# A change to a kernel

A Trainium2 kernel in Tile. Each change is traced through the code before it is run; then its result is given, and at the end why.

## The inputs

From the reference program:

~~~python
D_MODEL = 2048
BATCH = 1
SEQ = 256
DEPTH = 2
N_MIXERS = 2
N_CONV_LAYERS = (DEPTH + 1) // 2
N_RWKV_LAYERS = DEPTH // 2
CONV_WIDTH = 3
HEAD_SIZE = 64
N_HEADS = D_MODEL // HEAD_SIZE
D_DECAY_LORA = 96
D_AAA_LORA = 96
D_GATE_LORA = 256
D_FF = 5632
RMS_EPS = 1e-6
GN_EPS = 64e-5
L2_EPS = 1e-12
kernel_name = "hybrid_shortconv_rwkv7_convffn"
_first_inputs = setup_inputs
_narrow_inputs = setup_inputs
~~~

The reference program's inputs, by name, type and shape:

~~~text
x: float32 [1, 256, 2048]
norm_g: float32 [2, 4, 2048]
sc_w_in: float32 [1, 2048, 6144]
sc_conv: float32 [1, 3, 2048]
sc_w_out: float32 [1, 2048, 2048]
rw_mu: float32 [1, 6, 2048]
rw_wr: float32 [1, 2048, 2048]
rw_wk: float32 [1, 2048, 2048]
rw_wv: float32 [1, 2048, 2048]
rw_wo: float32 [1, 2048, 2048]
rw_w0: float32 [1, 2048]
rw_w1: float32 [1, 2048, 96]
rw_w2: float32 [1, 96, 2048]
rw_a0: float32 [1, 2048]
rw_a1: float32 [1, 2048, 96]
rw_a2: float32 [1, 96, 2048]
rw_g1: float32 [1, 2048, 256]
rw_g2: float32 [1, 256, 2048]
rw_kk: float32 [1, 2048]
rw_ka: float32 [1, 2048]
rw_rk: float32 [1, 32, 64]
rw_gn_g: float32 [1, 2048]
rw_gn_b: float32 [1, 2048]
ffn_w_up: float32 [2, 2048, 11264]
ffn_conv: float32 [2, 3, 11264]
ffn_conv_b: float32 [2, 11264]
ffn_w_down: float32 [2, 5632, 2048]
~~~

## The kernel

This version passes the check below. Parts that the changes do not touch are left out, as marked.

~~~python
from contextlib import ExitStack
from types import SimpleNamespace
import numpy as np
import concourse.bass as bass
import concourse.tile as tile
from concourse import mybir
from concourse._compat import with_exitstack
F32 = mybir.dt.float32
F32R = mybir.dt.float32r
F16 = mybir.dt.float16
AF = mybir.ActivationFunctionType
ALU = mybir.AluOpType
AX = mybir.AxisListType
PSUM = bass.MemoryType.PSUM
DRAM = bass.MemoryType.DRAM
P = 128
T = 256
NB = T // P
GC = 256
CH = 64
NCH = T // CH
HS = 64
RMS_EPS = 1e-6
GN_EPS = 64e-5
EM05 = 0.6065306597126334
LEVELS = (2, 4, 8, 16, 32)
NRES = 1024.0
C_ID = 0
C_MA = C_ID + P
C_MB = C_MA + P
C_LV = C_MB + P
C_M1 = C_LV + 64 * len(LEVELS)
C_I = C_M1 + 64
C_IND = C_I + 64
C_RST = C_IND + 2
C_N = C_RST + 2 * T
def constants():
    c = np.zeros((P, C_N), np.float32)
    c[:, C_ID:C_ID + P] = np.eye(P)
    r = np.arange(P)[:, None] % 64
    t = np.arange(64)[None, :]
    strict, incl = r < t, r <= t
    c[:, C_MA:C_MA + P] = np.concatenate([strict, incl], 1)
    c[:, C_MB:C_MB + P] = np.concatenate([incl, strict], 1)
    for i, m in enumerate(LEVELS):
        c[:, C_LV + 64 * i:C_LV + 64 * (i + 1)] = (r // (2 * m) == t // (2 * m)) & (r % (2 * m) >= m) & (t % (2 * m) < m)
# ... lines 47 to 49 left out
    c[64:, C_IND + 1] = 1
    c[:, C_RST:] = (np.arange(2 * T) % CH != 0)[None]
    return c
def vec_layout(D, FF):
    KT = D // P
    off, pos = {}, 0
    for name, n in [("sc", 3 * KT), ("mu", 6 * KT), ("w0", KT), ("a0", KT), ("kk", KT), ("ka", KT), ("rk", KT),
                    ("fc0", 3 * 2 * FF // P), ("fb0", 2 * FF // P), ("fc1", 3 * 2 * FF // P), ("fb1", 2 * FF // P)]:
        off[name] = pos
        pos += n
    return off, pos
@with_exitstack
def trunk(ctx: ExitStack, tc: tile.TileContext, x, ng, vec, cst, gnp, win, wout, up0, dn0, wl1, wv, wr, wk, wl2, wo,
          up1, dn1, out):
    nc = tc.nc
    D = x.shape[1]
    FF = dn0.shape[0] * P
    KT = D // P
    NG = D // GC
    NC5 = D // 512
    PAIRS = D // P
    VO, NV = vec_layout(D, FF)
    RAWW = min(2048, KT * GC)
    cpool = ctx.enter_context(tc.tile_pool(name="cpool", bufs=1))
    wraw = ctx.enter_context(tc.tile_pool(name="wraw", bufs=2))
    wspl = ctx.enter_context(tc.tile_pool(name="wspl", bufs=4))
    dram = ctx.enter_context(tc.tile_pool(name="dram", bufs=1, space=DRAM))
    vecs = cpool.tile([P, NV], F32, name="vecs")
    csts = cpool.tile([P, C_N], F32, name="csts")
    ident = csts[:, C_ID:C_ID + P]
    nhalf = cpool.tile([P, 8], F32, name="nhalf")
    nc.gpsimd.memset(nhalf, -0.5)
    def vcol(name, i):
        return vecs[:, VO[name] + i:VO[name] + i + 1]
    def load_w(src, pw):
        n = src.shape[-1]
        raw = wraw.tile([P, RAWW], F32, name="raw")
        nc.sync.dma_start(raw[:, :n], src)
        res = []
        for i in range(n // pw):
            hl = wspl.tile([P, 2, 1024], F32R, name="hl")
            s = raw[:, i * pw:(i + 1) * pw]
            nc.scalar.activation(hl[:, 0, :pw], s, AF.Copy)
            nc.vector.tensor_tensor(out=hl[:, 1, :pw], in0=s, in1=hl[:, 0, :pw].bitcast(F32), op=ALU.subtract)
            res.append(hl)
        return res
    def mm3(o, wh, wl, xh, xl, start, stop):
        nc.tensor.matmul(o, wh, xh, start=start, stop=False)
        nc.tensor.matmul(o, wh, xl, start=False, stop=False)
        nc.tensor.matmul(o, wl, xh, start=False, stop=stop)
    def split(hl_h, hl_l, src):
        nc.scalar.activation(hl_h, src, AF.Copy)
        nc.vector.tensor_tensor(out=hl_l, in0=src, in1=hl_h.bitcast(F32), op=ALU.subtract)
    def group_a(src, xs, ps):
        kt = 0
        for r in range(src.shape[-1] // RAWW):
            for hl in load_w(src[:, r * RAWW:(r + 1) * RAWW], 1024):
                for i in range(4):
                    for j in range(2):
                        c = i * GC + j * P
                        xh, xl = xs(kt, j)
                        mm3(ps[:, j, :T], hl[:, 0, c:c + P], hl[:, 1, c:c + P], xh, xl, kt == 0, kt == KT - 1)
                    kt += 1
    def proj_b(rows, get2, ppool, hpool):
        ps = [[ppool.tile([P, 512], F32, name="b") for _ in range(NC5)] for _ in range(NB)]
        nk = rows.shape[0]
        pw = min(1024, D)
        a = None
        for kt in range(nk):
            if kt % 2 == 0:
                src = get2(kt)
                a = hpool.tile([P, 2, 2, T], F32R, name="ahl")
                split(a[:, 0], a[:, 1], src)
            for pi, hl in enumerate(load_w(rows[kt], pw)):
                for blk in range(NB):
                    ah = a[:, 0, kt % 2, blk * P:(blk + 1) * P]
                    al = a[:, 1, kt % 2, blk * P:(blk + 1) * P]
                    for q in range(pw // 512):
                        o = ps[blk][pi * (pw // 512) + q]
                        mm3(o, ah, al, hl[:, 0, q * 512:(q + 1) * 512], hl[:, 1, q * 512:(q + 1) * 512],
                            kt == 0, kt == nk - 1)
        return ps
    def load_g(pool, i):
        g = pool.tile([P, D], F32, name="gb", bufs=2)
        nc.scalar.dma_start(g, ng[i:i + 1, :].partition_broadcast(P))
        return g
    def rstd(pool, acc):
        s = pool.tile([P, 1], F32, name="s")
        nc.vector.tensor_reduce(out=s, in_=acc, axis=AX.X, op=ALU.add)
        nc.vector.tensor_scalar(out=s, in0=s, scalar1=1.0, scalar2=RMS_EPS, op0=ALU.mult, op1=ALU.add)
        r = pool.tile([P, 1], F32, name="r")
        nc.gpsimd.tensor_tensor(out=r, in0=s, in1=nhalf[:, 0:1], op=ALU.pow)
        return r
    isd = float(D) ** -0.5
    def post(pool, ps, g, xres, blk):
        acc = pool.tile([P, NC5], F32, name="acc")
        us = []
        for n in range(NC5):
            sl = slice(n * 512, (n + 1) * 512)
            j = pool.tile([P, 512], F32, name="junk")
            nc.scalar.activation(j, ps[n], AF.Square, scale=isd, accum_out=acc[:, n:n + 1])
            u = pool.tile([P, 512], F32, name="u", bufs=2 * NC5)
            nc.vector.tensor_tensor(out=u, in0=ps[n], in1=g[:, sl], op=ALU.mult)
# ... lines 153 to 157 left out
    def pre(pool, ppool, g, xres, blk, evac):
        acc = pool.tile([P, NC5], F32, name="acc")
        for n in range(NC5):
            j = pool.tile([P, 512], F32, name="junk")
            nc.scalar.activation(j, xres[:, n * 512:(n + 1) * 512], AF.Square, scale=isd, accum_out=acc[:, n:n + 1])
        r = rstd(pool, acc)
        for n in range(NC5):
            sl = slice(n * 512, (n + 1) * 512)
            xn = pool.tile([P, 512], F32, name="xn")
            nc.vector.scalar_tensor_tensor(xn, xres[:, sl], r, g[:, sl], ALU.mult, ALU.mult)
            pt = ppool.tile([P, 4, P], F32, name="b")
            for i in range(4):
                nc.tensor.transpose(pt[:, i, :], xn[:, i * P:(i + 1) * P], ident)
            evac(pt, n * 4, blk)
    def evac_hl(xhl):
        def f(pt, kt0, blk):
            h = xhl[:, kt0:kt0 + 4, 0, blk * P:(blk + 1) * P]
            split(h, xhl[:, kt0:kt0 + 4, 1, blk * P:(blk + 1) * P], pt)
        return f
    def conv3(dst, ps, w, bias):
        if bias is None:
            nc.scalar.activation(dst, ps, AF.Identity, scale=w[2])
        else:
            nc.scalar.activation(dst, ps, AF.Identity, scale=w[2], bias=bias)
        nc.vector.scalar_tensor_tensor(dst[:, 1:], ps[:, :T - 1], w[1], dst[:, 1:], ALU.mult, ALU.add)
        nc.vector.scalar_tensor_tensor(dst[:, 2:], ps[:, :T - 2], w[0], dst[:, 2:], ALU.mult, ALU.add)
    def xsel(xhl):
        return lambda kt, j: (xhl[:, kt, 0, :], xhl[:, kt, 1, :])
    def conv_mixer(xhl, z, ppool, pool):
        for g in range(NG):
            cs = pool.tile([P, 2, T], F32, name="cs")
            hv = pool.tile([P, 2, T], F32, name="hv")
            y = pool.tile([P, 2, T], F32, name="y")
            for which in range(3):
                ps = ppool.tile([P, 2, 512], F32, name="a")
                group_a(win[3 * g + which], xsel(xhl), ps)
                if which == 0:
                    nc.scalar.activation(cs, ps[:, :, :T], AF.Copy)
                elif which == 1:
                    nc.vector.tensor_tensor(out=hv, in0=ps[:, :, :T], in1=cs, op=ALU.mult)
                    for j in range(2):
                        f = 2 * g + j
                        conv3(y[:, j], hv[:, j], [vcol("sc", t * KT + f) for t in range(3)], None)
                else:
                    nc.vector.tensor_tensor(out=z[:, 2 * g:2 * g + 2, :], in0=ps[:, :, :T], in1=y, op=ALU.mult)
    def ffn_up(xhl, ups, hid, fc, fb, ppool, pool):
        NF = FF // P
        for g in range(FF // GC):
            gate = pool.tile([P, 2, T], F32, name="gate")
            upv = pool.tile([P, 2, T], F32, name="upv")
            for which, dst in ((0, gate), (1, upv)):
                ps = ppool.tile([P, 2, 512], F32, name="a")
                group_a(ups[2 * g + which], xsel(xhl), ps)
                for j in range(2):
                    f = which * NF + 2 * g + j
                    conv3(dst[:, j], ps[:, j, :T], [vcol(fc, t * 2 * NF + f) for t in range(3)], vcol(fb, f))
                if which == 0:
                    nc.scalar.activation(gate, gate, AF.Silu)
            nc.vector.tensor_tensor(out=hid[:, 2 * g:2 * g + 2, :], in0=gate, in1=upv, op=ALU.mult)
    def rwkv(xT, ctx2):
        scr = SimpleNamespace(
            r=dram.tile([KT, P, T], F32, name="scr_r"),
            v=dram.tile([2, T, PAIRS * HS], F32, name="scr_v"),
            z=dram.tile([KT, P, T], F32, name="scr_z"))
        base = ctx2.enter_context(tc.tile_pool(name="rbase", bufs=1, side="right"))
        xv = base.tile([P, KT, 2, T], F32R, name="xkv")
        lhid = base.tile([P, 4, 2, T], F32R, name="lhid")
        hb = base.tile([P, 2, KT], F32, name="hb")
        hka = base.tile([P, 2, KT], F32, name="hka")
        i16 = base.tile([P, 64], F16, name="i16")
# ... lines 228 to 233 left out
        with tc.tile_pool(name="rvar", bufs=2) as vp, tc.tile_pool(name="rps", bufs=4, space=PSUM, reuse_waits="tile") as ppool:
            xx = vp.tile([P, KT, T], F32, name="xx", bufs=1)
# ... lines 236 to 238 left out
            def variant(m, k4, dst):
                xm = vp.tile([P, 4, T], F32, name="xm")
                for i in range(4):
                    kt = k4 + i
                    nc.vector.scalar_tensor_tensor(xm[:, i], xx[:, kt], vcol("mu", m * KT + kt), xT[:, kt, 1:T + 1],
                                                   ALU.mult, ALU.add)
                split(dst[:, :, 0, :], dst[:, :, 1, :], xm)
            for k4 in range(0, KT, 4):
                variant(3, k4, xv[:, k4:k4 + 4])
            for n in range(NC5):
                ps = ppool.tile([P, 2, 512], F32, name="a")
                kt = 0
                for r in range(KT * 512 // RAWW):
                    for hl in load_w(wv[n][:, r * RAWW:(r + 1) * RAWW], 1024):
                        for i in range(2):
                            for blk in range(NB):
                                mm3(ps[:, blk, :], xv[:, kt, 0, blk * P:(blk + 1) * P], xv[:, kt, 1, blk * P:(blk + 1) * P],
                                    hl[:, 0, i * 512:(i + 1) * 512], hl[:, 1, i * 512:(i + 1) * 512], kt == 0, kt == KT - 1)
                            kt += 1
                for blk in range(NB):
                    ve = vp.tile([P, 512], F32, name="ve")
                    nc.scalar.activation(ve, ps[:, blk, :], AF.Copy)
                    w = PAIRS * HS
                    for c0 in range(0, 512, min(512, w)):
                        col = n * 512 + c0
                        cw = min(512, w)
                        nc.scalar.dma_start(scr.v[col // w, blk * P:(blk + 1) * P, col % w:col % w + cw], ve[:, c0:c0 + cw])
            xr = vp.tile([P, KT, 2, T], F32R, name="xr", bufs=1)
            for k4 in range(0, KT, 4):
                variant(0, k4, xr[:, k4:k4 + 4])
            for g in range(NG):
                ps = ppool.tile([P, 2, 512], F32, name="a")
                group_a(wr[g], xsel(xr), ps)
                re = vp.tile([P, 2, T], F32, name="re")
                nc.scalar.activation(re, ps[:, :, :T], AF.Copy)
                nc.scalar.dma_start(scr.r[2 * g:2 * g + 2].rearrange("f p t -> p f t"), re)
            for which, ms in ((0, (1, 4)), (1, (5, 5))):
                ps = ppool.tile([P, 2, 512], F32, name="a")
                vts = {}
                def xs(kt, j):
                    m = ms[j]
                    if (kt // 4, m) not in vts:
                        vt = vp.tile([P, 4, 2, T], F32R, name=f"xl{j}", bufs=1)
                        variant(m, kt - kt % 4, vt)
                        vts[(kt // 4, m)] = vt
                    vt = vts[(kt // 4, m)]
                    return vt[:, kt % 4, 0, :], vt[:, kt % 4, 1, :]
                group_a(wl1[which], xs, ps)
                hf = vp.tile([P, 2, T], F32, name="hf")
                if which == 0:
                    nc.scalar.activation(hf[:, 0], ps[:, 0, :T], AF.Tanh)
                    nc.scalar.activation(hf[:, 1], ps[:, 1, :T], AF.Copy)
                else:
                    nc.scalar.activation(hf, ps[:, :, :T], AF.Tanh, scale=0.5)
                    nc.vector.tensor_scalar(out=hf, in0=hf, scalar1=0.5, scalar2=0.5, op0=ALU.mult, op1=ALU.add)
                split(lhid[:, 2 * which:2 * which + 2, 0, :], lhid[:, 2 * which:2 * which + 2, 1, :], hf)
            for k4 in range(0, KT, 4):
                variant(2, k4, xv[:, k4:k4 + 4])
        return scr, xv, lhid, hb, hka, i16
    def rwkv_heads(scr, xk, lhid, hb, hka, i16):
        with tc.tile_pool(name="kfm", bufs=1) as fm, tc.tile_pool(name="kx", bufs=2) as kx, \
                tc.tile_pool(name="kps", bufs=2, space=PSUM, reuse_waits="tile") as pa:
            def grp(a):
                return a.rearrange("p a (c t) -> p (a c) t", t=CH)
            def stage0(g, st):
                hl = load_w(wl2[g][:, :2 * GC], 2 * GC)[0]
                st.tw = kx.tile([P, 2, T], F32, name="tw")
                st.ta = kx.tile([P, 2, T], F32, name="ta")
                for which, dst in ((0, st.tw), (1, st.ta)):
                    ps = pa.tile([P, 2, T], F32, name="tl")
                    for j in range(2):
                        c = which * GC + j * P
                        mm3(ps[:, j], hl[:, 0, c:c + P], hl[:, 1, c:c + P], lhid[:, which, 0, :], lhid[:, which, 1, :],
                            True, True)
                        nc.scalar.activation(dst[:, j], ps[:, j], AF.Tanh, scale=0.5,
                                             bias=hb[:, which, 2 * g + j:2 * g + j + 1])
                    yield
                ps = pa.tile([P, 2, 512], F32, name="big", bufs=1)
                kt = 0
                for r in range(KT * GC // RAWW):
                    for hl in load_w(wk[g][:, r * RAWW:(r + 1) * RAWW], 1024):
                        for i in range(4):
                            for j in range(2):
                                c = i * GC + j * P
                                mm3(ps[:, j, :T], hl[:, 0, c:c + P], hl[:, 1, c:c + P], xk[:, kt, 0, :], xk[:, kt, 1, :],
                                    kt == 0, kt == KT - 1)
                            kt += 1
                            yield
                st.kr = kx.tile([P, 2, T], F32, name="kr")
                nc.scalar.activation(st.kr, ps[:, :, :T], AF.Copy)
                yield
            def stage1(g, st):
                tw, ta, kr = st.tw, st.ta, st.kr
                rr = fm.tile([P, 2, T], F32, name="rr")
                nc.gpsimd.dma_start(rr, scr.r[2 * g:2 * g + 2].rearrange("f p t -> p f t"))
                nc.vector.tensor_scalar(out=tw, in0=tw, scalar1=-0.5 * EM05, scalar2=-0.5 * EM05, op0=ALU.mult, op1=ALU.add)
                cc = fm.tile([P, 2, T], F32, name="cc")
                nc.vector.tensor_tensor_scan(cc.rearrange("p a t -> p (a t)"), csts[:, C_RST:C_RST + 2 * T],
                                             tw.rearrange("p a t -> p (a t)"), 0.0, ALU.mult, ALU.add)
                Pt = fm.tile([P, 8, CH + 1], F32, name="Pt")
                nc.gpsimd.memset(Pt[:, :, 0:1], 1.0)
                nc.scalar.activation(Pt[:, :, 1:], grp(cc), AF.Exp)
                pinv = fm.tile([P, 2, T], F32, name="pinv")
                nc.scalar.activation(pinv, cc, AF.Exp, scale=-1.0)
                st.pc = kx.tile([P, 2, NCH], F32, name="pc", bufs=3)
                nc.gpsimd.tensor_copy(st.pc.rearrange("p a c -> p (a c)"), Pt[:, :, CH])
                kf = fm.tile([P, 2, T], F32, name="kf")
                for j in range(2):
                    f = 2 * g + j
                    nc.scalar.activation(kf[:, j], ta[:, j], AF.Identity, scale=hka[:, 0, f:f + 1], bias=hka[:, 1, f:f + 1])
                nc.vector.scalar_tensor_tensor(ta, ta, 1.0, pinv, ALU.add, ALU.mult)
                nc.vector.tensor_tensor(out=kf, in0=kf, in1=pinv, op=ALU.mult)
                yield
                BK = fm.tile([P, 8, 3, CH], F32, name="BK")
                st.BK = BK
                kk = fm.tile([P, 2, T], F32, name="kk")
                sq = fm.tile([P, 2, T], F32, name="sq")
                for j in range(2):
                    nc.scalar.activation(kk[:, j], kr[:, j], AF.Identity, scale=vcol("kk", 2 * g + j))
                nc.scalar.activation(sq, kk, AF.Square)
                nc.vector.tensor_tensor(out=BK.rearrange("p (a c) s t -> p a c s t", a=2)[:, :, :, 1, :],
                                        in0=kr.rearrange("p a (c t) -> p a c t", t=CH),
                                        in1=kf.rearrange("p a (c t) -> p a c t", t=CH), op=ALU.mult)
                yield
                pss = pa.tile([P, 512], F32, name="tl")
                for j in range(2):
# ... lines 365 to 368 left out
                ri = fm.tile([P, 8], F32, name="ri")
                nc.vector.tensor_scalar(out=ri, in0=pss[:, 0:8], scalar1=1e-24, scalar2=None, op0=ALU.max)
                nc.gpsimd.tensor_tensor(out=ri, in0=ri, in1=nhalf, op=ALU.pow)
                prb = pa.tile([P, 512], F32, name="tl")
                rx = fm.tile([P, 8, 64], F32, name="rx")
                nc.scalar.activation(rx, ri.unsqueeze(2).broadcast_to([P, 8, 64]), AF.Copy)
                for j in range(2):
                    for b in range(NB):
                        i = 2 * j + b
                        nc.tensor.matmul(prb[:, i * P:(i + 1) * P], rx[:, 2 * i:2 * i + 2, :].rearrange("p a b -> p (a b)"),
                                         ident, start=True, stop=True)
                yield
                nc.vector.scalar_tensor_tensor(kk.rearrange("p a t -> p (a t)"), kk.rearrange("p a t -> p (a t)"), -1.0,
                                               prb, ALU.mult, ALU.mult)
                nc.vector.scalar_tensor_tensor(BK[:, :, 0, :], grp(ta), -0.5, grp(kk), ALU.mult, ALU.mult)
                nc.gpsimd.tensor_copy(BK[:, :, 2, :], BK[:, :, 0, :])
                FA = kx.tile([P, 2, 8, P], F32, name="FA")
                st.FA = FA
                for s, lo in ((0, 0), (1, 64)):
                    R = slice(lo, lo + 64)
                    ca, cr = (0, 64) if s == 0 else (64, 0)
                    nc.vector.tensor_tensor(out=FA[R, s, :, ca:ca + 64], in0=grp(kk)[R], in1=Pt[R, :, 0:CH], op=ALU.mult)
                    nc.vector.tensor_tensor(out=FA[R, s, :, cr:cr + 64], in0=grp(rr)[R], in1=Pt[R, :, 1:CH + 1], op=ALU.mult)
                yield
                rk = fm.tile([P, 8, CH], F32, name="rk")
                for s, lo in ((0, 0), (1, 64)):
                    R = slice(lo, lo + 64)
                    cr = 64 if s == 0 else 0
                    nc.gpsimd.tensor_tensor(out=rk[R], in0=FA[R, s, :, cr:cr + 64], in1=BK[R, :, 1, :], op=ALU.mult)
                pb = pa.tile([P, 512], F32, name="tl")
# ... lines 399 to 405 left out
                st.bon = kx.tile([P, NCH, 2], F32, name="bon", bufs=3)
                nc.vector.tensor_copy(st.bon.rearrange("p c a -> p (c a)"), pb[:, 0:8])
                yield
                LM = kx.tile([P, 8, P], F32, name="LM")
# ... lines 410 to 412 left out
                for a in range(2):
                    q = slice(a * NCH, (a + 1) * NCH)
                    pA = pa.tile([P, NCH, P], F32, name="tl")
# ... lines 416 to 422 left out
                    pB = pa.tile([P, NCH, P], F32, name="tl")
# ... lines 424 to 433 left out
                st.BT = kx.tile([P, 2, 2, NCH - 1, CH], F32, name="BT")
                for s, lo in ((0, 0), (1, 64)):
                    pt = pa.tile([P, 512], F32, name="tl")
# ... lines 437 to 444 left out
            def stage2(g, st):
                LM = st.LM
                st.T1 = kx.tile([P, NCH, 2, 2, HS], F32, name="T1")
# ... lines 448 to 453 left out
                def mm16(ps, lhsT, rhs):
                    for i in range(8):
                        for lo in (0, 64):
                            R = slice(lo, lo + 64)
                            nc.tensor.matmul(ps[R, i, :], lhsT[R, i, :], rhs(R, i), start=True, stop=True)
                def bc(col):
                    return csts[:, col:col + 64].unsqueeze(1).broadcast_to([P, 8, 64])
                LT = fm.tile([P, 8, CH], F16, name="LT")
                nc.scalar.activation(LT, LM[:, :, 0:64], AF.Copy)
                W = fm.tile([P, 8, CH], F16, name="W", bufs=2)
                nc.gpsimd.tensor_tensor(out=W, in0=LM[:, :, 0:64], in1=bc(C_M1), op=ALU.mult)
                nc.gpsimd.tensor_tensor(out=W, in0=W, in1=bc(C_I), op=ALU.add)
                ps = pa.tile([P, 8, CH], F32, name="inv")
                mm16(ps, W, lambda R, i: i16[R])
                X = fm.tile([P, 8, CH], F16, name="X", bufs=2)
                nc.scalar.activation(X, ps, AF.Copy)
                yield
                for li in range(len(LEVELS)):
                    ps = pa.tile([P, 8, CH], F32, name="inv")
                    mm16(ps, LT, lambda R, i: X[R, i, :])
                    Tt = fm.tile([P, 8, CH], F16, name="Tt")
                    nc.vector.tensor_tensor(out=Tt, in0=ps, in1=bc(C_LV + 64 * li), op=ALU.mult)
                    yield
                    ps = pa.tile([P, 8, CH], F32, name="inv")
                    mm16(ps, W, lambda R, i: Tt[R, i, :])
                    Xn = fm.tile([P, 8, CH], F16, name="X", bufs=2)
                    nc.vector.tensor_tensor(out=Xn, in0=ps, in1=X, op=ALU.add)
                    X = Xn
                    yield
                    ps = pa.tile([P, 8, CH], F32, name="inv")
                    mm16(ps, X, lambda R, i: i16[R])
                    W = fm.tile([P, 8, CH], F16, name="W", bufs=2)
                    nc.scalar.activation(W, ps, AF.Copy)
                    yield
                X32 = fm.tile([P, 8, CH], F32, name="X32")
                nc.scalar.activation(X32, X, AF.Copy)
                ps = pa.tile([P, 8, CH], F32, name="inv")
                mm16(ps, LM[:, :, 0:64], lambda R, i: X32[R, i, :])
                nc.vector.tensor_tensor(out=X32, in0=ps, in1=X, op=ALU.subtract)
                R16 = fm.tile([P, 8, CH], F16, name="R16")
# ... lines 494 to 496 left out
                ps = pa.tile([P, 8, CH], F32, name="inv")
                mm16(ps, R16, lambda R, i: W[R, i, :])
                st.W32 = fm.tile([P, 8, CH], F32, name="W32", bufs=2)
                nc.vector.scalar_tensor_tensor(st.W32, ps, 1.0 / NRES, W, ALU.mult, ALU.add)
                yield
            def stage3(g, st):
                FA, T1, LM, BT, W32 = st.FA, st.T1, st.LM, st.BT, st.W32
                Y = fm.tile([P, NCH, 2, HS], F32, name="Y")
                halves = ((0, slice(0, 64)), (1, slice(64, 128)))
                for c in range(NCH):
                    psF = pa.tile([P, 2, 2, HS], F32, name="mn")
# ... lines 508 to 510 left out
                    FE = fm.tile([P, 2, 2, HS], F32, name="FE", bufs=2)
                    nc.scalar.activation(FE, psF, AF.Copy)
                    yield
                    SP = None
                    if 0 < c < NCH - 1:
                        SP = fm.tile([P, 2, HS], F32, name="SP")
# ... lines 517 to 519 left out
                    psU = pa.tile([P, 2, HS], F32, name="mn")
# ... lines 521 to 526 left out
                    if c < NCH - 1:
                        psS = pa.tile([P, 2, HS], F32, name="mn")
# ... lines 529 to 540 left out
                    psY = pa.tile([P, 2, HS], F32, name="mn")
                    for a in range(2):
                        for s, R in halves:
                            O = slice(64, 128) if s == 0 else slice(0, 64)
# ... lines 545 to 549 left out
                gn = fm.tile([P, 2, 2, HS], F32, name="gn", bufs=2)
# ... lines 551 to 554 left out
                mn = fm.tile([P, 8], F32, name="mean")
# ... lines 556 to 558 left out
                y2 = fm.tile([P, 8, HS], F32, name="y2")
                nc.scalar.activation(y2, Y8, AF.Square, scale=HS ** -0.5)
                vr = fm.tile([P, 8], F32, name="vr")
                nc.vector.tensor_reduce(out=vr, in_=y2, axis=AX.X, op=ALU.add)
                nc.vector.tensor_scalar(out=vr, in0=vr, scalar1=1.0, scalar2=GN_EPS, op0=ALU.mult, op1=ALU.add)
                nc.gpsimd.tensor_tensor(out=vr, in0=vr, in1=nhalf, op=ALU.pow)
                yield
                bv = fm.tile([P, NCH, 2, HS], F32, name="bv")
                for s in range(2):
                    R = slice(64 * (1 - s), 64 * (1 - s) + 64)
# ... lines 569 to 573 left out
                nc.vector.tensor_tensor(out=Y, in0=Y, in1=bv, op=ALU.add)
                yield
                hl = load_w(wl2[g][:, 2 * GC:], 2 * GC)[0]
                ps = pa.tile([P, 2, T], F32, name="mn")
                for j in range(2):
                    for k in range(2):
                        c = k * GC + j * P
                        mm3(ps[:, j], hl[:, 0, c:c + P], hl[:, 1, c:c + P], lhid[:, 2 + k, 0, :], lhid[:, 2 + k, 1, :],
                            k == 0, k == 1)
                gT = fm.tile([P, 2, T], F32, name="gT")
                nc.scalar.activation(gT, ps, AF.Copy)
                yield
                pt = pa.tile([P, NCH, P], F32, name="mn")
                for c in range(NCH):
                    nc.tensor.transpose(pt[:, c, :], Y[:, c].rearrange("p a v -> p (a v)"), ident)
                zT = fm.tile([P, 2, T], F32, name="zT", bufs=2)
                for a in range(2):
                    for s in range(2):
                        nc.scalar.activation(zT[64 * s:64 * s + 64, a].rearrange("p (c t) -> p c t", t=CH),
                                             pt[64 * a:64 * a + 64, :, 64 * (1 - s):64 * (1 - s) + 64], AF.Copy)
                nc.gpsimd.tensor_tensor(out=zT, in0=zT, in1=gT, op=ALU.mult)
                nc.gpsimd.dma_start(scr.z[2 * g:2 * g + 2].rearrange("f p t -> p f t"), zT)
                yield
            sts = [SimpleNamespace() for _ in range(NG)]
            stages = (stage0, stage1, stage2, stage3)
# ... lines 599 to 604 left out
    def boundary(ppool, ps, gpost, gpre, xres, evac):
        with tc.tile_pool(name="nrm", bufs=2, reuse_waits="tile") as pool:
            ga = load_g(pool, gpost)
            gb = load_g(pool, gpre) if gpre is not None else None
            for b in range(NB):
                if ps is not None:
                    post(pool, ps[b], ga, xres[b], b)
                if gb is not None:
                    pre(pool, ppool, gb, xres[b], b, evac)
    nc.gpsimd.dma_start(csts, cst)
    nc.gpsimd.dma_start(vecs, vec)
    xdr = dram.tile([NB, P, D], F32, name="xdr")
    rx = ExitStack()
    lx = ExitStack()
    xpool = rx.enter_context(tc.tile_pool(name="xres", bufs=1, side="right"))
    xres = [xpool.tile([P, D], F32, name=f"xr{b}") for b in range(NB)]
    for b in range(NB):
        nc.gpsimd.dma_start(xres[b], x[b * P:(b + 1) * P, :])
    with tc.tile_pool(name="xhl0", bufs=1, side="right") as xp:
        xhl = xp.tile([P, KT, 2, T], F32R, name="xhl")
        with tc.tile_pool(name="psb", bufs=8, space=PSUM, reuse_waits="tile") as ppb, tc.tile_pool(name="nrm0", bufs=2, reuse_waits="tile") as pool:
            g0 = load_g(pool, 0)
            for b in range(NB):
                pre(pool, ppb, g0, xres[b], b, evac_hl(xhl))
        with tc.tile_pool(name="zp", bufs=1) as zp:
            z = zp.tile([P, KT, T], F32, name="z")
            with tc.tile_pool(name="psa", bufs=4, space=PSUM, reuse_waits="tile") as ppa, tc.tile_pool(name="cm", bufs=2) as pool:
                conv_mixer(xhl, z, ppa, pool)
            with tc.tile_pool(name="psb", bufs=8, space=PSUM, reuse_waits="tile") as ppb, tc.tile_pool(name="ah", bufs=2) as hp:
                ps = proj_b(wout, lambda kt: z[:, kt:kt + 2, :], ppb, hp)
                boundary(ppb, ps, 1, 2, xres, evac_hl(xhl))
        xtp = lx.enter_context(tc.tile_pool(name="xTp", bufs=1))
        xT = xtp.tile([P, KT, T + 1], F32, name="xT")
        hx = ExitStack()
        hpool = hx.enter_context(tc.tile_pool(name="hid", bufs=1))
        hid = hpool.tile([P, FF // P, T], F32, name="hid")
        with tc.tile_pool(name="psa", bufs=4, space=PSUM, reuse_waits="tile") as ppa, tc.tile_pool(name="fu", bufs=2) as pool:
            ffn_up(xhl, up0, hid, "fc0", "fb0", ppa, pool)
    with tc.tile_pool(name="psb", bufs=8, space=PSUM, reuse_waits="tile") as ppb, tc.tile_pool(name="ah", bufs=2) as hp:
        ps = proj_b(dn0, lambda kt: hid[:, kt:kt + 2, :], ppb, hp)
        def evac_f(pt, kt0, blk):
            nc.scalar.activation(xT[:, kt0:kt0 + 4, 1 + blk * P:1 + (blk + 1) * P], pt, AF.Copy)
        nc.gpsimd.memset(xT[:, :, 0:1], 0.0)
        boundary(ppb, ps, 3, 4, xres, evac_f)
# ... lines 649 to 651 left out
    rx.close()
    with ExitStack() as es:
        r = rwkv(xT, es)
        lx.close()
        rwkv_heads(*r)
        scr = r[0]
    with ExitStack() as es:
        xpool = es.enter_context(tc.tile_pool(name="xres", bufs=1, side="right"))
        xres = [xpool.tile([P, D], F32, name=f"xr{b}") for b in range(NB)]
        for b in range(NB):
            nc.gpsimd.dma_start(xres[b], xdr[b])
        xp = es.enter_context(tc.tile_pool(name="xhl1", bufs=1))
        xhl = xp.tile([P, KT, 2, T], F32R, name="xhl")
        with tc.tile_pool(name="psb", bufs=8, space=PSUM, reuse_waits="tile") as ppb, tc.tile_pool(name="ah", bufs=2) as hp:
            def getz(kt):
                zt = hp.tile([P, 2, T], F32, name="zt", bufs=4)
                nc.gpsimd.dma_start(zt, scr.z[kt:kt + 2].rearrange("f p t -> p f t"))
                return zt
            ps = proj_b(wo, getz, ppb, hp)
            boundary(ppb, ps, 5, 6, xres, evac_hl(xhl))
        with tc.tile_pool(name="hid", bufs=1) as hpool:
            hid = hpool.tile([P, FF // P, T], F32, name="hid")
            with tc.tile_pool(name="psa", bufs=4, space=PSUM, reuse_waits="tile") as ppa, tc.tile_pool(name="fu", bufs=2) as pool:
                ffn_up(xhl, up1, hid, "fc1", "fb1", ppa, pool)
            with tc.tile_pool(name="psb", bufs=8, space=PSUM, reuse_waits="tile") as ppb, tc.tile_pool(name="ah", bufs=2) as hp:
                ps = proj_b(dn1, lambda kt: hid[:, kt:kt + 2, :], ppb, hp)
# ... lines 678 to 680 left out
ORDER = ("x", "ng", "vec", "cst", "gnp", "win", "wout", "up0", "dn0", "wl1", "wv", "wr", "wk", "wl2", "wo", "up1", "dn1")
def layout(x, norm_g, sc_w_in, sc_conv, sc_w_out, rw_mu, rw_wr, rw_wk, rw_wv, rw_wo, rw_w0, rw_w1, rw_w2, rw_a0, rw_a1,
           rw_a2, rw_g1, rw_g2, rw_kk, rw_ka, rw_rk, rw_gn_g, rw_gn_b, ffn_w_up, ffn_conv, ffn_conv_b, ffn_w_down):
    D = x.shape[-1]
    FF = ffn_w_down.shape[1]
    KT, NG, NF = D // P, D // GC, FF // P
    def cols(w, n):
        k, c = w.shape
        return np.ascontiguousarray(w.reshape(k // P, P, c // n, n).transpose(2, 1, 0, 3)).reshape(c // n, P, k // P * n)
    def fm(v):
        return v.reshape(-1, P).T
    def padc(w):
        return np.concatenate([w, np.zeros((w.shape[0], P - w.shape[1]), w.dtype)], 1)
    def order2(w, n):
        c = cols(w, GC)
        c = c.reshape(n, c.shape[0] // n, *c.shape[1:])
        return np.ascontiguousarray(c.transpose(1, 0, 2, 3)).reshape(-1, *c.shape[2:])
    o = {}
    o["x"] = np.ascontiguousarray(x[0])
    o["ng"] = np.ascontiguousarray(norm_g.reshape(-1, D))
    vs = [fm(sc_conv[0]), fm(rw_mu[0]), fm(rw_w0[0]), fm(rw_a0[0]), fm(rw_kk[0]), fm(rw_ka[0]), fm(rw_rk[0]),
          fm(ffn_conv[0]), fm(ffn_conv_b[0]), fm(ffn_conv[1]), fm(ffn_conv_b[1])]
    o["vec"] = np.ascontiguousarray(np.concatenate(vs, 1))
    o["cst"] = constants()
    def heads(v):
        return v.reshape(-1, D // P, 2, HS).transpose(2, 0, 1, 3).reshape(2, -1, D // 2)
    o["gnp"] = np.ascontiguousarray(heads(np.stack([rw_gn_g[0], rw_gn_b[0]])))
    b, c, h = np.split(sc_w_in[0], 3, 1)
    o["win"] = order2(np.concatenate([c, h, b], 1), 3)
    o["wout"] = sc_w_out[0].reshape(KT, P, D)
    o["wo"] = rw_wo[0].reshape(KT, P, D)
    for i in range(2):
        o[f"up{i}"] = order2(ffn_w_up[i], 2)
        o[f"dn{i}"] = ffn_w_down[i].reshape(NF, P, D)
    o["wl1"] = cols(np.concatenate([padc(rw_w1[0]), padc(rw_a1[0]), rw_g1[0]], 1), GC)
    o["wv"] = cols(np.ascontiguousarray(heads(rw_wv[0]).transpose(1, 0, 2)).reshape(D, D), 512)
    o["wr"] = cols(rw_wr[0], GC)
    o["wk"] = cols(rw_wk[0], GC)
    pads = [np.ascontiguousarray(padc(w.T).T) for w in (rw_w2[0], rw_a2[0])]
    l2 = np.stack([pads[0], pads[1], rw_g2[0][:P], rw_g2[0][P:]])
    o["wl2"] = np.ascontiguousarray(l2.reshape(4, P, NG, GC).transpose(2, 1, 0, 3)).reshape(NG, P, 4 * GC)
    return {k: np.ascontiguousarray(o[k]) for k in ORDER}
def kernel(**inputs):
    import concourse.bacc as bacc
    from concourse.bass_utils import run_bass_kernel_spmd
    arrays = layout(**{k: np.asarray(v) for k, v in inputs.items()})
    nc = bacc.Bacc("TRN2", target_bir_lowering=False, num_devices=1)
    feed, args = {}, []
    for n, a in arrays.items():
        feed[f"in_{n}_dram"] = a
        args.append(nc.dram_tensor(f"in_{n}_dram", a.shape, mybir.dt.from_np(a.dtype), kind="ExternalInput").ap())
    shape = arrays["x"].shape
    args.append(nc.dram_tensor("out_0_dram", shape, F32, kind="ExternalOutput").ap())
    with tile.TileContext(nc) as tc:
        trunk(tc, *args)
    r = run_bass_kernel_spmd(nc, [feed], core_ids=[0])
    return r.results[0]["out_0_dram"].reshape(1, *shape)
~~~

## The check

Each version is built for the chip and then run in the instruction-level simulator with its race detector on. The run must end, and the outputs must be finite and agree with the reference within bounds. A version can fail by a data race, a semaphore race, a deadlock, NaN or inf, wrong values, a read of memory that it has not written, or a refusal by the build. The simulator fills memory that was never written with NaN and refuses most reads of bytes that still belong to an earlier tile. Tile gives a tile its slot at its first write; tiles of one tag take their slots in the order in which the code first writes them, while other ready work may be reordered; a deadlock over slots is found when the kernel is built. The race detector takes semaphore waits and drains, with what follows from them, as order. Queue order serves between TensorE's matmuls and transposes, except in the row-tile case below; on another engine it does not order a compute instruction's write after an earlier compute instruction's read, whatever the distance. It also counts as data races, when nothing orders them, two engines on one PSUM bank and 32-partition quadrant, reads included; two matmuls from different row tiles of one tiling mode into one bank and quadrant; and two Pool instructions in which different Q7 cores both read or both write the same 16 partitions, the cores being counted from each operand's start partition. A wait on an engine's compute instruction covers its earlier compute instructions. Most reads of SBUF or PSUM bytes last written under another tensor's name are refused, padding included.

## Change 1, to the kernel above

~~~diff
--- before.py
+++ after.py
@@ -69,7 +69,7 @@
     NC5 = D // 512
     PAIRS = D // P
     VO, NV = vec_layout(D, FF)
-    RAWW = min(2048, KT * GC)
+    RAWW = min(2048, KT * P * 2)
     cpool = ctx.enter_context(tc.tile_pool(name="cpool", bufs=1))
     wraw = ctx.enter_context(tc.tile_pool(name="wraw", bufs=2))
     wspl = ctx.enter_context(tc.tile_pool(name="wspl", bufs=4))
@@ -100,16 +100,19 @@
     def split(hl_h, hl_l, src):
         nc.scalar.activation(hl_h, src, AF.Copy)
         nc.vector.tensor_tensor(out=hl_l, in0=src, in1=hl_h.bitcast(F32), op=ALU.subtract)
-    def group_a(src, xs, ps):
+    def group_a(src, xs, ps, j):
         kt = 0
-        for r in range(src.shape[-1] // RAWW):
-            for hl in load_w(src[:, r * RAWW:(r + 1) * RAWW], 1024):
-                for i in range(4):
-                    for j in range(2):
-                        c = i * GC + j * P
-                        xh, xl = xs(kt, j)
-                        mm3(ps[:, j, :T], hl[:, 0, c:c + P], hl[:, 1, c:c + P], xh, xl, kt == 0, kt == KT - 1)
-                    kt += 1
+        for hl in load_w(src, 1024 if KT >= 8 else KT * P):
+            for i in range(min(8, KT)):
+                c = i * P
+                xh, xl = xs(kt, j)
+                mm3(ps, hl[:, 0, c:c + P], hl[:, 1, c:c + P], xh, xl, kt == 0, kt == KT - 1)
+                kt += 1
+                yield
+    def group2(src2, xs, ps):
+        for j in range(2):
+            for _ in group_a(src2[j], xs, ps[:, j, :], j):
+                pass
     def proj_b(rows, get2, ppool, hpool):
         ps = [[ppool.tile([P, 512], F32, name="b") for _ in range(NC5)] for _ in range(NB)]
         nk = rows.shape[0]
@@ -189,28 +192,28 @@
             hv = pool.tile([P, 2, T], F32, name="hv")
             y = pool.tile([P, 2, T], F32, name="y")
             for which in range(3):
-                ps = ppool.tile([P, 2, 512], F32, name="a")
-                group_a(win[3 * g + which], xsel(xhl), ps)
+                ps = ppool.tile([P, 2, T], F32, name="a")
+                group2(win[2 * (3 * g + which):], xsel(xhl), ps)
                 if which == 0:
-                    nc.scalar.activation(cs, ps[:, :, :T], AF.Copy)
+                    nc.scalar.activation(cs, ps, AF.Copy)
                 elif which == 1:
-                    nc.vector.tensor_tensor(out=hv, in0=ps[:, :, :T], in1=cs, op=ALU.mult)
+                    nc.vector.tensor_tensor(out=hv, in0=ps, in1=cs, op=ALU.mult)
                     for j in range(2):
                         f = 2 * g + j
                         conv3(y[:, j], hv[:, j], [vcol("sc", t * KT + f) for t in range(3)], None)
                 else:
-                    nc.vector.tensor_tensor(out=z[:, 2 * g:2 * g + 2, :], in0=ps[:, :, :T], in1=y, op=ALU.mult)
+                    nc.vector.tensor_tensor(out=z[:, 2 * g:2 * g + 2, :], in0=ps, in1=y, op=ALU.mult)
     def ffn_up(xhl, ups, hid, fc, fb, ppool, pool):
         NF = FF // P
         for g in range(FF // GC):
             gate = pool.tile([P, 2, T], F32, name="gate")
             upv = pool.tile([P, 2, T], F32, name="upv")
             for which, dst in ((0, gate), (1, upv)):
-                ps = ppool.tile([P, 2, 512], F32, name="a")
-                group_a(ups[2 * g + which], xsel(xhl), ps)
+                ps = ppool.tile([P, 2, T], F32, name="a")
+                group2(ups[2 * (2 * g + which):], xsel(xhl), ps)
                 for j in range(2):
                     f = which * NF + 2 * g + j
-                    conv3(dst[:, j], ps[:, j, :T], [vcol(fc, t * 2 * NF + f) for t in range(3)], vcol(fb, f))
+                    conv3(dst[:, j], ps[:, j], [vcol(fc, t * 2 * NF + f) for t in range(3)], vcol(fb, f))
                 if which == 0:
                     nc.scalar.activation(gate, gate, AF.Silu)
             nc.vector.tensor_tensor(out=hid[:, 2 * g:2 * g + 2, :], in0=gate, in1=upv, op=ALU.mult)
@@ -246,7 +249,7 @@
             for k4 in range(0, KT, 4):
                 variant(3, k4, xv[:, k4:k4 + 4])
             for n in range(NC5):
-                ps = ppool.tile([P, 2, 512], F32, name="a")
+                ps = ppool.tile([P, 2, 512], F32, name="v", bufs=2)
                 kt = 0
                 for r in range(KT * 512 // RAWW):
                     for hl in load_w(wv[n][:, r * RAWW:(r + 1) * RAWW], 1024):
@@ -267,13 +270,13 @@
             for k4 in range(0, KT, 4):
                 variant(0, k4, xr[:, k4:k4 + 4])
             for g in range(NG):
-                ps = ppool.tile([P, 2, 512], F32, name="a")
-                group_a(wr[g], xsel(xr), ps)
+                ps = ppool.tile([P, 2, T], F32, name="a")
+                group2(wr[2 * g:], xsel(xr), ps)
                 re = vp.tile([P, 2, T], F32, name="re")
-                nc.scalar.activation(re, ps[:, :, :T], AF.Copy)
+                nc.scalar.activation(re, ps, AF.Copy)
                 nc.scalar.dma_start(scr.r[2 * g:2 * g + 2].rearrange("f p t -> p f t"), re)
             for which, ms in ((0, (1, 4)), (1, (5, 5))):
-                ps = ppool.tile([P, 2, 512], F32, name="a")
+                ps = ppool.tile([P, 2, 512], F32, name="v", bufs=2)
                 vts = {}
                 def xs(kt, j):
                     m = ms[j]
@@ -283,7 +286,15 @@
                         vts[(kt // 4, m)] = vt
                     vt = vts[(kt // 4, m)]
                     return vt[:, kt % 4, 0, :], vt[:, kt % 4, 1, :]
-                group_a(wl1[which], xs, ps)
+                kt = 0
+                for r in range(KT * GC // RAWW):
+                    for hl in load_w(wl1[which][:, r * RAWW:(r + 1) * RAWW], 1024):
+                        for i in range(4):
+                            for j in range(2):
+                                c = i * GC + j * P
+                                xh, xl = xs(kt, j)
+                                mm3(ps[:, j, :T], hl[:, 0, c:c + P], hl[:, 1, c:c + P], xh, xl, kt == 0, kt == KT - 1)
+                            kt += 1
                 hf = vp.tile([P, 2, T], F32, name="hf")
                 if which == 0:
                     nc.scalar.activation(hf[:, 0], ps[:, 0, :T], AF.Tanh)
@@ -313,19 +324,11 @@
                         nc.scalar.activation(dst[:, j], ps[:, j], AF.Tanh, scale=0.5,
                                              bias=hb[:, which, 2 * g + j:2 * g + j + 1])
                     yield
-                ps = pa.tile([P, 2, 512], F32, name="big", bufs=1)
-                kt = 0
-                for r in range(KT * GC // RAWW):
-                    for hl in load_w(wk[g][:, r * RAWW:(r + 1) * RAWW], 1024):
-                        for i in range(4):
-                            for j in range(2):
-                                c = i * GC + j * P
-                                mm3(ps[:, j, :T], hl[:, 0, c:c + P], hl[:, 1, c:c + P], xk[:, kt, 0, :], xk[:, kt, 1, :],
-                                    kt == 0, kt == KT - 1)
-                            kt += 1
-                            yield
+                ps = pa.tile([P, 2, T], F32, name="big")
+                for j in range(2):
+                    yield from group_a(wk[2 * g + j], xsel(xk), ps[:, j], j)
                 st.kr = kx.tile([P, 2, T], F32, name="kr")
-                nc.scalar.activation(st.kr, ps[:, :, :T], AF.Copy)
+                nc.scalar.activation(st.kr, ps, AF.Copy)
                 yield
             def stage1(g, st):
                 tw, ta, kr = st.tw, st.ta, st.kr
@@ -628,7 +631,7 @@
                 pre(pool, ppb, g0, xres[b], b, evac_hl(xhl))
         with tc.tile_pool(name="zp", bufs=1) as zp:
             z = zp.tile([P, KT, T], F32, name="z")
-            with tc.tile_pool(name="psa", bufs=4, space=PSUM, reuse_waits="tile") as ppa, tc.tile_pool(name="cm", bufs=2) as pool:
+            with tc.tile_pool(name="psa", bufs=8, space=PSUM, reuse_waits="tile") as ppa, tc.tile_pool(name="cm", bufs=2) as pool:
                 conv_mixer(xhl, z, ppa, pool)
             with tc.tile_pool(name="psb", bufs=8, space=PSUM, reuse_waits="tile") as ppb, tc.tile_pool(name="ah", bufs=2) as hp:
                 ps = proj_b(wout, lambda kt: z[:, kt:kt + 2, :], ppb, hp)
@@ -638,7 +641,7 @@
         hx = ExitStack()
         hpool = hx.enter_context(tc.tile_pool(name="hid", bufs=1))
         hid = hpool.tile([P, FF // P, T], F32, name="hid")
-        with tc.tile_pool(name="psa", bufs=4, space=PSUM, reuse_waits="tile") as ppa, tc.tile_pool(name="fu", bufs=2) as pool:
+        with tc.tile_pool(name="psa", bufs=8, space=PSUM, reuse_waits="tile") as ppa, tc.tile_pool(name="fu", bufs=2) as pool:
             ffn_up(xhl, up0, hid, "fc0", "fb0", ppa, pool)
     with tc.tile_pool(name="psb", bufs=8, space=PSUM, reuse_waits="tile") as ppb, tc.tile_pool(name="ah", bufs=2) as hp:
         ps = proj_b(dn0, lambda kt: hid[:, kt:kt + 2, :], ppb, hp)
@@ -671,7 +674,7 @@
             boundary(ppb, ps, 5, 6, xres, evac_hl(xhl))
         with tc.tile_pool(name="hid", bufs=1) as hpool:
             hid = hpool.tile([P, FF // P, T], F32, name="hid")
-            with tc.tile_pool(name="psa", bufs=4, space=PSUM, reuse_waits="tile") as ppa, tc.tile_pool(name="fu", bufs=2) as pool:
+            with tc.tile_pool(name="psa", bufs=8, space=PSUM, reuse_waits="tile") as ppa, tc.tile_pool(name="fu", bufs=2) as pool:
                 ffn_up(xhl, up1, hid, "fc1", "fb1", ppa, pool)
             with tc.tile_pool(name="psb", bufs=8, space=PSUM, reuse_waits="tile") as ppb, tc.tile_pool(name="ah", bufs=2) as hp:
                 ps = proj_b(dn1, lambda kt: hid[:, kt:kt + 2, :], ppb, hp)
@@ -692,9 +695,9 @@
     def padc(w):
         return np.concatenate([w, np.zeros((w.shape[0], P - w.shape[1]), w.dtype)], 1)
     def order2(w, n):
-        c = cols(w, GC)
-        c = c.reshape(n, c.shape[0] // n, *c.shape[1:])
-        return np.ascontiguousarray(c.transpose(1, 0, 2, 3)).reshape(-1, *c.shape[2:])
+        c = cols(w, P)
+        c = c.reshape(n, c.shape[0] // n // 2, 2, *c.shape[1:])
+        return np.ascontiguousarray(c.transpose(1, 0, 2, 3, 4)).reshape(-1, *c.shape[3:])
     o = {}
     o["x"] = np.ascontiguousarray(x[0])
     o["ng"] = np.ascontiguousarray(norm_g.reshape(-1, D))
@@ -714,8 +717,8 @@
         o[f"dn{i}"] = ffn_w_down[i].reshape(NF, P, D)
     o["wl1"] = cols(np.concatenate([padc(rw_w1[0]), padc(rw_a1[0]), rw_g1[0]], 1), GC)
     o["wv"] = cols(np.ascontiguousarray(heads(rw_wv[0]).transpose(1, 0, 2)).reshape(D, D), 512)
-    o["wr"] = cols(rw_wr[0], GC)
-    o["wk"] = cols(rw_wk[0], GC)
+    o["wr"] = cols(rw_wr[0], P)
+    o["wk"] = cols(rw_wk[0], P)
     pads = [np.ascontiguousarray(padc(w.T).T) for w in (rw_w2[0], rw_a2[0])]
     l2 = np.stack([pads[0], pads[1], rw_g2[0][:P], rw_g2[0][P:]])
     o["wl2"] = np.ascontiguousarray(l2.reshape(4, P, NG, GC).transpose(2, 1, 0, 3)).reshape(NG, P, 4 * GC)
~~~

### Trace

1. The hunks, in order.
- `RAWW = min(2048, KT * P * 2)`: the width of `raw`.
- `group_a` becomes a generator over one 128-column block. `group2` drives it for j=0, 1.
- `conv_mixer` and `ffn_up`: tag `a` shrinks from [P,2,512] to [P,2,T], and the `win`/`ups` indices double.
- `rwkv`: the V projection and the `wl1` loop move to tag `v`, `bufs=2`. `wr` uses `group2`, and `wl1` carries the old loop inline.
- `stage0`: `big` becomes [P,2,T] with the pool's two slots. `wk` is read by block with `yield from`, and has more yields.
- Three `psa` pools go from 4 to 8 slots.
- Host: `order2`, `wr` and `wk` are packed with n=P.

2. Constants. KT = 2048/128 = 16, and GC = 256 = 2P. `KT * P * 2` = 4096, so RAWW stays 2048. `raw` stays 8192 bytes per partition and `hl` keeps [P,2,1024]. No SBUF tile grows.

3. Are the PSUM banks enough? [P,2,256] fp32 is 2048 bytes, one bank.
- `psa`: 8 slots of one bank, 8 in total.
- `rps`: `a` has 4 slots of one bank, and `v` has 2 slots of [P,2,512], two banks each. The total is 4 + 4 = 8.
- `kps`: `tl`, `inv` and `mn` have 2 slots of one bank each, 6 banks. `big` was 1 slot of two banks and is now 2 slots of one. The total is 8.

Before the change both `rps` (4 × 2) and `kps` were already full, so an unseen tag has no room to exist in the passing code. The space closes.

4. Do the loops of `group_a` cover K? `src` is `win[...][j]`, [128, 2048]. `load_w(src, 1024)` has n = 2048, fills `raw[:, :2048]` exactly, and returns 2048//1024 = 2 tiles.
- First trip: kt=0, c=0, start.
- Middle: the second `hl`, i=0, kt=8, c=0, which is raw column 1024 = 8·128.
- Last: i=7, c=896, end 1024, kt=15, stop.

`min(8, KT)` = 8, and 2 × 8 = 16 = KT. Each slice of 128 weight columns meets `xhl[:, kt]`. This matches `cols`, whose row holds k-tile times n, with n=128.

5. Does `order2` match the index? For `win`, `cols(w, P)` gives (6144/128, 128, 2048) = (48,128,2048). The reshape is (3, 8, 2, 128, 2048), and the transpose (1,0,2,3,4) gives (8,3,2,128,2048). `c` is rebound before `c.shape[3:]` is read, so that is (128,2048), and the result is (48,128,2048). The flat index is 2(3g+which)+j, which is what `win[2 * (3 * g + which):]` and then `src2[j]` pick. At g=7, which=2 the slice is `win[46:]` with two rows, and j=1 is row 47, the last. The source block within the section is 2g+j, the f used by `vcol("sc", ...)`.

For `ups`, 11264/128 = 88 blocks reshape to (2, 22, 2, ...). The index is 2(2g+which)+j. FF//GC = 22, and the last is 2(42+1)+1 = 87. Both are right.

6. `wr` and `wk`: `cols(..., P)` gives (16,128,2048). `wr[2 * g:]` with j and `wk[2 * g + j]` reach 15 at g=7. Both outputs land at ps[:, j], feature tile 2g+j, the same place as before.

`wl1` keeps `cols(..., GC)`, (2,128,4096). The inline loop has r in 0..1, two `hl` each and i in 0..3, so kt runs 0..15 and c reaches 768+128+128 = 1024. `xs` is still called in (kt, j) order, so the single-slot `xl0`/`xl1` tiles rotate as before.

7. Does the second half's `start` destroy the first half? Both halves now share one bank. As the Trainium skill's PSUM page states, a first matmul clears written bits over the whole 2 KiB bank and all quadrants it writes, not data. The danger is two groups open at once. In `group2`, j=0 runs from kt=0 to kt=15 with `stop=stop` on the last `wl` product, and only then does j=1 begin. The clear at j=1, kt=0 meets no open group in that bank; j=0's sums are final and stay. In `stage0`, `yield from group_a(..., j)` finishes j=0 before j=1 too, and matmuls of other stages between yields write other tiles, hence other banks. Where j stays the inner loop (`wl1`), the tile is `v` at [P,2,512], so j=0 and j=1 are in separate banks. That is precisely the place where the one-bank shape would have failed, and it was not given it.

8. Can ScalarE and VectorE meet in one bank? In `ffn_up`, `conv3(dst[:, j], ps[:, j], ...)` has ScalarE read ps[:, 0], then VectorE read it twice after the write of `dst`. For j=1, ScalarE's read of ps[:, 1] was in another bank before and is now in the same one as VectorE's reads of ps[:, 0]. No data dependency orders that pair. Tile, however, tracks dependencies by bank and serialises any same-bank pair of two engines within one tensor; both reads are of the tensor `ps`. `post` gives the same kind of pair: an `activation` Square and a `tensor_tensor` both read `ps[n]`, with different outputs. This costs time, not order. TensorE's next writes into the bank come through slot reuse of `a`, which waits for the tile's release.

In `conv_mixer` each `ps` has a single reader instruction. `hv[:, j]` is SBUF.

9. Are operands legal? The matmul output `ps[:, j, :]` is [128,256] fp32, 1024 bytes inside one bank. The activation reading [P,2,T] from PSUM and the `tensor_tensor` with one PSUM input are within the rules. GpSimd gains no PSUM operand. `re`, `cs` and `st.kr` are [P,2,T], matching `ps`.

10. Is a slot deadlock made in `stage0`? `load_w` for `wk` ran twice per g (two r trips) with two `hl` each; it still does, once per j. Counting `wl2`, 5 `hl` tiles per g as before. Each pair is read over 16 yields instead of 8. Between them `stage3` may take one `hl` via `load_w(wl2[g][:, 2 * GC:], ...)`, with its reads in the same stretch before its next yield. Live at once: 2 + 1 = 3 of 4 slots. The next pair is requested only after both earlier ones have had their last matmul in code order, so no first write waits on a later-coded read. `raw` is consumed inside `load_w`.

The driver's lines 599 to 604 are left out. `stage0` now has 32 projection yields against 16. Its `tl` tiles are closed before those yields, and `big` has a single user and two slots, so stretching holds nothing another stage needs, except `hl` as counted.

11. Names: `xsel` is defined in `trunk`, before `rwkv_heads` runs, and `xk` is [P,KT,2,T], which suits it. Every call of the old signature is replaced: `win`, `ups` and `wr` by `group2`, and `wl1` by the inline loop; the inline loop of `wk` is replaced by `yield from`. No generator is left undriven. PSUM bytes read: both halves of every [P,2,T] tile are fully written before their readers; in `wl1`, the readers take `:T` only.

12. Weighing. The riskiest new access is j=1's `start` in the bank that holds j=0's finished sums, closed by the j-outer loops of `group2` and `stage0`. Second is ScalarE against VectorE on one bank in `conv3`, closed by bank tracking within a tensor. Packing, bank totals and slots agree by count. What remains is the unseen stage driver. The forecast is that the version passes.

Verdict before the run: it passes the check (chance of passing: 93 in 100).

### Result

The version passed the check.

## Why change 1 passed

A near version deadlocked:

~~~text
DeadlockException: Deadlock detected!
Tile xl0_12478 (needed by I-12484, InstActivation from kernel.py::101) is waiting for a slot of tag 'xl0' (without tag= or offset=, a tile's tag is its name) of pool 'rvar' (bufs=1); all of that tag's slots are held by xl0_12458.
Tile hl_12641 (needed by I-12642, InstActivation from kernel.py::92) is waiting for a slot of tag 'hl' (without tag= or offset=, a tile's tag is its name) of pool 'wspl' (bufs=4); all of that tag's slots are held by hl_12452, hl_12455, hl_12540, hl_12543.
[cut]
~~~

From that version to this one:

~~~diff
--- before.py
+++ after.py
@@ -277,5 +277,5 @@
                 nc.scalar.dma_start(scr.r[2 * g:2 * g + 2].rearrange("f p t -> p f t"), re)
             for which, ms in ((0, (1, 4)), (1, (5, 5))):
-                ps = ppool.tile([P, 2, T], F32, name="a")
+                ps = ppool.tile([P, 2, 512], F32, name="v", bufs=2)
                 vts = {}
                 def xs(kt, j):
@@ -287,11 +287,19 @@
                     vt = vts[(kt // 4, m)]
                     return vt[:, kt % 4, 0, :], vt[:, kt % 4, 1, :]
-                group2(wl1[2 * which:], xs, ps)
+                kt = 0
+                for r in range(KT * GC // RAWW):
+                    for hl in load_w(wl1[which][:, r * RAWW:(r + 1) * RAWW], 1024):
+                        for i in range(4):
+                            for j in range(2):
+                                c = i * GC + j * P
+                                xh, xl = xs(kt, j)
+                                mm3(ps[:, j, :T], hl[:, 0, c:c + P], hl[:, 1, c:c + P], xh, xl, kt == 0, kt == KT - 1)
+                            kt += 1
                 hf = vp.tile([P, 2, T], F32, name="hf")
                 if which == 0:
-                    nc.scalar.activation(hf[:, 0], ps[:, 0], AF.Tanh)
-                    nc.scalar.activation(hf[:, 1], ps[:, 1], AF.Copy)
+                    nc.scalar.activation(hf[:, 0], ps[:, 0, :T], AF.Tanh)
+                    nc.scalar.activation(hf[:, 1], ps[:, 1, :T], AF.Copy)
                 else:
-                    nc.scalar.activation(hf, ps, AF.Tanh, scale=0.5)
+                    nc.scalar.activation(hf, ps[:, :, :T], AF.Tanh, scale=0.5)
                     nc.vector.tensor_scalar(out=hf, in0=hf, scalar1=0.5, scalar2=0.5, op0=ALU.mult, op1=ALU.add)
                 split(lhid[:, 2 * which:2 * which + 2, 0, :], lhid[:, 2 * which:2 * which + 2, 1, :], hf)
@@ -708,5 +716,5 @@
         o[f"up{i}"] = order2(ffn_w_up[i], 2)
         o[f"dn{i}"] = ffn_w_down[i].reshape(NF, P, D)
-    o["wl1"] = cols(np.concatenate([padc(rw_w1[0]), padc(rw_a1[0]), rw_g1[0]], 1), P)
+    o["wl1"] = cols(np.concatenate([padc(rw_w1[0]), padc(rw_a1[0]), rw_g1[0]], 1), GC)
     o["wv"] = cols(np.ascontiguousarray(heads(rw_wv[0]).transpose(1, 0, 2)).reshape(D, D), 512)
     o["wr"] = cols(rw_wr[0], P)
~~~

The easiest break was the `wl1` projection. `ms` is `(5, 5)` for `which == 1`, and `vts` is keyed by `(kt // 4, m)`, so j=0 and j=1 share each mixed tile. All four tiles (kt // 4 = 0 to 3) are named `xl0`, with `bufs=1`. The passing version keeps `for j in range(2):` inside the kt loop. Both halves read the tile of kt 0 to 3 before `xs(4, 0)` makes the next one, so its release never depends on later code.

The near version called `group2(wl1[2 * which:], xs, ps)`, which runs all 16 kt of j=0 first. The second `xl0` is then written at kt=4, while the first is still owed to j=1, kt 0 to 3. Those matmuls come later in the code, behind j=0's matmuls that need the second tile. The message shows this: `xl0_12478` waits and `xl0_12458` holds the only slot. The four `hl` holders are likely the two weight tiles of each half, with the next `load_w` waiting behind them.

The deciding rule comes from the check's text on slots and the message: a slot is reused only after its holder's last reader, and a cycle is found at build. For `which == 0`, `ms = (1, 4)` gives each half its own tiles, so that order alone would make no such cycle.

On a chip. No chip run of this version is shown, and a pass in the simulator leaves that open.

The trace in hindsight. Step 6 decided it: "`xs` is still called in (kt, j) order" is the protection. It did not say that `(5, 5)` makes both halves share `xl0`, so it never showed why the order is needed. Step 12 ranked the `start` clear and bank sharing highest instead; step 7's closing of the clear, by the j-outer loops, is sound.

The recounts agree: 8 banks in each pool, last `ups` index 87, 16 and 32 yields, and 3 of 4 `hl` slots live.

Step 10 rested partly on the left-out stage driver. The pass settles its slot doubt at build, and in the simulator step 8's ordering of ScalarE and VectorE on one bank.

To carry over. When an inner loop over output halves is moved outside the K loop, check every operand cached or shared between the halves: with `bufs=1`, no reader of one tile may have to stand behind work that needs the next tile of that tag, as j=1's matmuls did in the near version.
